# A change to a kernel

A Trainium2 kernel in raw Bass. Each change is traced through the code before it is run; then its result is given, and at the end why.

## The inputs

From the reference program:

~~~python
D_MODEL = 1024
BATCH = 1
SEQ = 256
DEPTH = 1
RET_HEADS = 4
RET_QK_DIM = 128
RET_V_DIM = 256
RET_CHUNK = 128
RET_QK_W = RET_HEADS * RET_QK_DIM
RET_V_W = RET_HEADS * RET_V_DIM
NA_HEADS = 8
NA_HEAD_DIM = 64
NA_W = NA_HEADS * NA_HEAD_DIM
GRID_W = 64
NA_WIN_ROWS = 8
NA_WIN_COLS = 16
NA_Q_BLOCK_COLS = 16
NA_K_BLOCK_COLS = 32
NA_REL_ROWS = 2 * NA_WIN_ROWS - 1
NA_REL_COLS = 2 * NA_WIN_COLS - 1
D_FF = 2816
RMS_EPS = 1e-6
ROPE_BASE = 10000.0
NEG_INF = -1e30
MIX_SPLITS = (RET_QK_W, RET_QK_W, RET_V_W, RET_V_W, NA_W, NA_W, NA_W, D_MODEL, D_MODEL)
MIX_IN_W = sum(MIX_SPLITS)
DEPTH_2 = 2
N_MIXERS = 2
N_MOBA_LAYERS = (DEPTH_2 + 1) // 2
N_DIFF_LAYERS = DEPTH_2 // 2
MOBA_HEAD_DIM = 64
MOBA_HEADS = D_MODEL // MOBA_HEAD_DIM
MOBA_BLOCK = 256
MOBA_TOPK = 3
MOBA_Q_CHUNK = 16
DIFF_HEAD_DIM = 64
DIFF_HEADS = D_MODEL // (2 * DIFF_HEAD_DIM)
DIFF_Q_BLOCK = 128
D_FF_2 = 4 * D_MODEL
ROPE_THETA = 500000.0
MOBA_ROT = MOBA_HEAD_DIM // 4
LN_EPS = 1e-5
def setup_inputs(seed=0):
    out = dict(first_inputs(seed))
    for name, value in second_inputs(seed + 1).items():
        if name != "x":
            out[name + "_2"] = value
    return out
def setup_inputs(seed=0):
    import zlib
    import numpy as np
    out = dict(_drawn_inputs(seed))
    spreads = {}
    factors = {'na_rel_bias': 8.0,
     'ffn2_post_norm': 3.357,
     'diff_lam_q1_2': 5.783,
     'diff_lam_k1_2': 4.168,
     'diff_lam_k2_2': 3.695,
     'diff_subln_g_2': 8.0}
    for name, (base, spread) in spreads.items():
        noise = np.random.default_rng([zlib.crc32(name.encode()), seed]).standard_normal(out[name].shape)
        drawn = base * np.exp(spread * noise) if base else spread * noise
        out[name] = __import__('jax').numpy.asarray(drawn.astype(out[name].dtype))
    for name, factor in factors.items():
        out[name] = (out[name] * factor).astype(out[name].dtype)
    return out
~~~

## The kernel

This version passes the check below. Parts that the changes do not touch are left out, as marked.

~~~python
from contextlib import ExitStack
from dataclasses import dataclass
from typing import Any
import math
import numpy as np
import concourse.bass as bass
from concourse import mybir
ALU = mybir.AluOpType
ACT = mybir.ActivationFunctionType
AX = mybir.AxisListType
F32 = mybir.dt.float32
F32R = mybir.dt.float32r
U32 = mybir.dt.uint32
I32 = mybir.dt.int32
P = 128
SEQ = 256
NT = SEQ // P
D = 1024
KD = D // P
BANK = 512
# ... lines 21 to 26 left out
UNIT = 2048
RING = 4
AHEAD = 3
RET_H, RET_DK, RET_DV = 4, 128, 256
NA_H, NA_D = 8, 64
GRID = 64
# ... lines 33 to 36 left out
HD = 64
RMS_EPS, LN_EPS, SUBLN_EPS = 1e-6, 1e-5, 1e-5
ALPHA = 4.0 ** 0.25
LAMBDA_INIT = 0.8 - 0.6 * math.exp(-0.3)
NEG = -1e30
MIX_COLS = {"rq": 0, "rk": 512, "rv": 1024, "rg": 2048, "nq": 3072, "nk": 3584, "nv": 4096,
            "gr": 4608, "gn": 5632}
MIX_BLOCKS = [("rq", 0), ("rk", 0), ("nq", 0), ("nk", 0), ("rv", 0), ("rv", 1), ("nv", 0), ("rg", 0), ("rg", 1),
              ("gr", 0), ("gr", 1), ("gn", 0), ("gn", 1)]
N_MIX = len(MIX_BLOCKS)
QKV_BLOCKS = [("q", 0), ("k", 0), ("v", 0), ("q", 1), ("k", 1), ("v", 1)]
QKV_COL = {"q": 0, "k": D, "v": 2 * D}
U_FFN1 = 0
U_MIX = U_FFN1 + 3 * N_FF
U_FFN2 = U_MIX + 2 * N_MIX + 2 + 4 + 4
U_MOBA = U_FFN2 + 3 * N_FF
U_MLP1 = U_MOBA + 2 * len(QKV_BLOCKS) + 4
U_DIFF = U_MLP1 + 4 * N_MLP
U_MLP2 = U_DIFF + 2 * len(QKV_BLOCKS) + 4
N_UNITS = U_MLP2 + 4 * N_MLP
B_FFN1, B_FFN2 = 0, N_FF
B_MLP1 = 2 * N_FF
B_MLP2 = B_MLP1 + N_MLP
PB_MIX, PB_MOBA = 0, N_MIX
PB_DIFF = N_MIX + len(QKV_BLOCKS)
S_FFN1, S_MIX, S_FFN2, S_MOBA, S_MLP1, S_DIFF, S_MLP2 = range(7)
LAST_UNIT = {S_FFN1: U_MIX - 1, S_MIX: U_FFN2 - 1, S_FFN2: U_MOBA - 1, S_MOBA: U_MLP1 - 1, S_MLP1: U_DIFF - 1,
             S_DIFF: U_MLP2 - 1, S_MLP2: N_UNITS - 1}
CH_START = 0
CH_MIX = 8
CH_NA, CH_RET, CH_MERGED = 16, 20, 28
CH_FFN2, CH_MOBA = 36, 44
CH_MOBA_O, CH_MLP1, CH_DIFF, CH_DIFF_O, CH_MLP2 = 52, 60, 68, 76, 84
# ... lines 70 to 80 stand in the diff
@dataclass
class Count:
    base: int
    per: int = 0
    turn: Any = None
    def __add__(self, n):
        return Count(self.base + n, self.per, self.turn)
    def value(self, scale=1, plus=0):
        v = self.base * scale + plus
        return v if self.turn is None else self.turn * (self.per * scale) + v
    def slot(self, ring=RING):
        assert self.turn is None or self.per % ring == 0
        return self.base % ring
class Steps:
    def __init__(self, sem):
        self.sem, self.n = sem, 0
    def inc(self, ins):
        ins.then_inc(self.sem, 1)
        self.n += 1
    def wait(self, eng):
        eng.wait_ge(self.sem, self.n)
def two_blocks_kernel(nc, d, out):
    with ExitStack() as ctx:
        def sb(name, shape, dt=F32):
            return ctx.enter_context(nc.sbuf_tensor(name, shape, dt))
        def sem(name):
            return ctx.enter_context(nc.semaphore(name))
        w_raw = sb("w_raw", [P, RING, UNIT])
        hi_w = sb("hi_w", [P, RING, UNIT], F32R)
        lo_w = sb("lo_w", [P, RING, UNIT], F32R)
        x = sb("x", [P, NT, D])
        xT_hi = sb("xT_hi", [P, KD, SEQ], F32R)
        xT_lo = sb("xT_lo", [P, KD, SEQ], F32R)
# ... lines 114 to 117 left out
        area = sb("area", [P, 13824])
# ... lines 119 to 123 left out
        c_act = sb("c_act", [P, KD])
        aff_a = sb("aff_a", [P, 4, KD])
        aff_b = sb("aff_b", [P, 4, KD])
# ... lines 127 to 178 left out
        o2 = part(8192, 2048, NT)
        probs = part(10240, 768)
        probs_w = part(11008, 384)
        rope2_t = [part(11392 + 128 * i, 128, NT) for i in range(4)]
        probsT = part(11904, 768)
        causal = part(12672, 3 * P)
        rot2 = part(13056, 4 * 8 * ROT).rearrange("p (c t n) -> p c t n", c=2, t=NT)
        vec_rows, adab_rows = area[0:96, 0:P], area[0:96, P:2 * P]
        rel = area[0:REL_USED * NA_H, 11264 - P:11264]
        mod_rows = piece_acc[0:96, 0, 0:P]
        row_a, row_g, row_b = (aux[:, i * D:(i + 1) * D] for i in range(3))
        relu_t = [aux[:, 1024 + 512 * i:1536 + 512 * i] for i in range(2)]
        rot1 = aux[:, 2048:2304].rearrange("p (c t n) -> p c t n", c=2, t=NT)
        rope1_t = [aux[:, 2304 + 256 * i:2560 + 256 * i] for i in range(4)]
        row_ffn = part(12288, D)
        squares_of = aux[:, 3584:4096].rearrange("p (t n) -> p t n", t=NT)
        affine = [aux[:, 3072 + SEQ * i:3072 + SEQ * (i + 1)] for i in range(2)]
        w_landed = [sem(f"w_landed{i}") for i in range(RING)]
        w_hi, w_lo, w_used = sem("w_hi"), sem("w_lo"), sem("w_used")
        act_done, hid_done = sem("act_done"), sem("hid_done")
        hidT, hidT_hi, hidT_lo = sem("hidT"), sem("hidT_hi"), sem("hidT_lo")
        tile0_done = sem("tile0_done")
        sq_done = sem("sq_done")
        norm_done = [sem("norm_done0"), sem("norm_done1")]
        shift_done = sem("shift_done")
        chunksT = sem("chunksT")
        ch_act, ch_lo = sem("ch_act"), sem("ch_lo")
        x_new = sem("x_new")
        xsq_done, rstd_x_done = sem("xsq_done"), sem("rstd_x_done")
        proj_out = sem("proj_out")
        rot_done, headT, headT_out = sem("rot_done"), sem("headT"), sem("headT_out")
        mod_landed = [sem("mod_landed0"), sem("mod_landed1")]
# ... lines 211 to 217 stand in the diff
        exponent_done, decay_done = sem("exponent_done"), sem("decay_done")
        ret_s, ret_p, ret_y, ret_sq, ret_out = (sem("ret_" + n) for n in ("scores", "probs", "sums", "squares", "out"))
        gate_rg, gated, half_merged, merged = sem("gate_rg"), sem("gated"), sem("half_merged"), sem("merged")
        rel_zero, rel_in, rel_out, bias_in, bias_done = (
            sem(n) for n in ("rel_zero", "rel_in", "rel_out", "bias_in", "bias_done"))
        at_s, at_m, at_e, at_w, at_t, at_p, at_sq, at_o, at_out = (
            sem("at_" + n) for n in ("scores", "max", "exp", "weights", "weightsT", "weightsT_out", "squares",
                                     "outputs", "outputs_out"))
        mod_fin, mod_T, mod_row, mod_st = sem("mod_fin"), sem("mod_T"), sem("mod_row"), sem("mod_st")
        x_fin, stored = sem("x_fin"), sem("stored")
        block = ctx.enter_context(nc.Block())
        def chunk_off(s, k):
            if s in (S_FFN1, S_FFN2, S_MLP1):
                return (6, 0)[k // 4] * BANK + (k % 4) * SEQ
            return k * SEQ
        @block.sync
        def _(sp):
            def slot_free(u):
                if u.turn is not None or u.base >= RING:
                    sp.wait_ge(w_lo, u.value(1, 1 - RING))
            def unit(u, src, k):
                slot_free(u)
                dst = w_raw[:, u.slot(), :].rearrange("p (k n) -> p k n", k=k)
                sp.dma_start(dst, src).then_inc(w_landed[u.slot()], 32)
            def swiglu_in(u, w, i, half):
                slot_free(u)
                dst = w_raw[:, u.slot(), :].rearrange("p (k g f) -> p k g f", k=4, g=2)
                for g in range(2):
                    src = w[:, 4 * half:4 * half + 4, g, bass.ds(i.value(FF_B), FF_B)]
                    sp.dma_start(dst[:, :, g, :], src).then_inc(w_landed[u.slot()], 16)
            def swiglu(u0, w_in, w_out):
                w_in = w_in.rearrange("(k p) (g f) -> p k g f", p=P, g=2)
                w_out = w_out.rearrange("(b k p) n -> p b k n", p=P, k=2)
                def out_unit(u, i):
                    slot_free(u)
                    dst = w_raw[:, u.slot(), :].rearrange("p (k n) -> p k n", k=2)
                    src = w_out[:, bass.ds(i.value(), 1), :, :].rearrange("p b k n -> p (b k) n")
                    sp.dma_start(dst, src).then_inc(w_landed[u.slot()], 32)
# ... lines 256 to 298 left out
            sp.dma_start(ident[:, :], d["ident"]).then_inc(ld_x, 16)
            for t in range(NT):
                sp.dma_start(x[:, t, :], d["x"][0, t * P:(t + 1) * P, :]).then_inc(ld_x, 16)
# ... lines 302 to 327 left out
        def _(pe):
            def three(dst, lhs_hi, lhs_lo, rhs_hi, rhs_lo, start, stop):
                pe.matmul(dst, lhs_hi, rhs_hi, start=start, stop=False)
                pe.matmul(dst, lhs_lo, rhs_hi, start=False, stop=False)
                return pe.matmul(dst, lhs_hi, rhs_lo, start=False, stop=stop)
# ... lines 333 to 369 left out
            def x_chunks(s, src):
                for t in range(NT):
                    if s >= 0:
                        pe.wait_ge(norm_done[t], s + 1)
                    for k in range(KD):
# ... lines 375 to 387 left out
            def piece_columns(p, i, col):
                pe.wait_ge(mod_step, p.value(KD, KD))
# ... lines 390 to 427 left out
                down_unit(Count(u0 + 3 * N_FF - 1), 0, False, True, tile0=True)
                pe.wait_ge(piece_out, p0 + N_FF + 1)
            def mlp(u0, b0, ch):
                def up(u, b, i, half, ch=None, busy=True):
                    if half == 0 and busy:
                        pair_free(b)
                    pair = 4 + 2 * (i % 2)
                    in_unit(u, xT, 4 * half, [pair, pair + 1], half == 0, half == 1, ch)
                def step(u, b, i, first=False):
                    up(u, b + 1, i + 1, 0, busy=not first)
                    hidden_T(b, i, 4)
                    up(u + 1, b + 1, i + 1, 1)
                    pe.wait_ge(hidT_lo, b.value(1, 1))
                    down_unit(u + 2, 0, first, False)
                    down_unit(u + 3, 2, False, False)
                for half in range(2):
                    up(Count(u0 + half), Count(b0), 0, half, ch, busy=False)
                step(Count(u0 + 2), Count(b0), 0, first=True)
                with pe.Fori(0, (N_MLP - 2) // 2) as turn:
                    for j in range(2):
                        step(Count(u0 + 6 + 4 * j, 8, turn), Count(b0 + 1 + j, 2, turn), 1 + j)
                last = Count(b0 + N_MLP - 1)
                hidden_T(last, N_MLP - 1, 4)
                pe.wait_ge(hidT_lo, last.value(1, 1))
                for t in range(NT):
                    down_unit(Count(u0 + 4 * N_MLP - 2), 0, False, False, tiles=[t])
                    down_unit(Count(u0 + 4 * N_MLP - 1), 2, False, True, tile0=True, tiles=[t])
            def proj(u0, pb, b, half, ch):
                if b >= 2 and half == 0:
                    pe.wait_ge(proj_out, pb + b - 1)
                pair = 4 + 2 * (b % 2)
                in_unit(Count(u0 + 2 * b + half), xT, 4 * half, [pair, pair + 1], half == 0, half == 1,
                        ch if b == 0 else None)
# ... lines 461 to 466 stand in the diff
            pe.wait_ge(ones_set, 1)
            swiglu(U_FFN1, B_FFN1, 0, CH_START)
            x_chunks(S_FFN1, x)
            def ret_scores(h):
                pe.wait_ge(headT_out, 3)
                if h >= 2:
                    pe.wait_ge(ret_p, h - 1)
                for m in range(NT):
                    off = (h % 2) * BANK + m * SEQ
                    mm = pe.matmul(ps[:, off:off + SEQ], kT[:, h, m * P:(m + 1) * P], qT[:, h, :],
                                   start=True, stop=True)
                mm.then_inc(ret_s, 1)
            def ret_outputs(h):
                pe.wait_ge(ret_p, h + 1)
                pe.wait_ge(proj_out, PB_MIX + 5 + h // 2)
                pe.wait_ge(headT_out, 4)
                if h >= 2:
                    pe.wait_ge(ret_out, h - 1)
                for t in range(NT):
                    for m in range(NT):
                        off = (2 + h % 2) * BANK + t * RET_DV
                        mm = pe.matmul(ps[:, off:off + RET_DV],
                                       ret_probs[h % 2][:, m * SEQ + t * P:m * SEQ + (t + 1) * P],
                                       v_nat[:, m, h * RET_DV:(h + 1) * RET_DV], start=m == 0, stop=m == NT - 1)
                mm.then_inc(ret_y, 1)
            def na_scores_of(h):
                pe.wait_ge(headT_out, 4)
                pe.wait_ge(ret_p, RET_H)
                if h >= 2:
                    pe.wait_ge(at_m, h - 1)
                row = slice(NA_D * (h % 2), NA_D * (h % 2) + NA_D)
                for t in range(NT):
# ... lines 499 to 553 left out
            chunks_of(y_nat, 0, KD, 0)
# ... lines 555 to 562 left out
            pe.wait_ge(ch_lo, CH_RET + KD)
# ... lines 564 to 584 left out
            def attention(u0, pb, hb, ab, ch, ch_o, diff):
# ... lines 586 to 603 left out
                def weights_T(c):
                    if diff:
                        pe.wait_ge(at_w, c + 1)
# ... lines 607 to 611 left out
                    src, n = (probs_w, 3) if diff else (probs, 6)
# ... lines 613 to 616 left out
                def outputs(c):
# ... lines 618 to 620 left out
                    n_e, width = (1, 2 * HD) if diff else (2, HD)
# ... lines 622 to 639 left out
                for slot, events in ATTENTION:
# ... lines 641 to 663 left out
        def _(act):
            def split_hi(u):
                if u.turn is None and u.base >= N_UNITS:
                    return
                act.wait_ge(w_landed[u.slot()], u_landed(u))
                if u.turn is not None or u.base >= RING:
                    act.wait_ge(w_used, u.value(1, 1 - RING))
                act.activation(hi_w[:, u.slot(), :], w_raw[:, u.slot(), :], ACT.Copy).then_inc(w_hi, 1)
# ... lines 672 to 674 left out
            def chunk_his(first, n, off, dst, dst0, scale=None):
                for k in range(n):
                    act.wait_ge(chunksT, first + (k | 1) + 1)
                    src = ps[:, off(k):off(k) + SEQ]
                    act.activation(dst[:, dst0 + k, :], src, ACT.Copy,
                                   scale=1.0 if scale is None else scale[:, k:k + 1]).then_inc(ch_act, 1)
            def chunk_affine(s, j):
                first = CH_AFTER[s]
                for k in range(KD):
# ... lines 684 to 711 left out
            def swiglu(u0, b0, n, between=None):
# ... lines 713 to 731 left out
                def step(u, b, i):
                    split_hi(u + AHEAD)
                    hidden_hi(b, i)
                    split_hi(u + (AHEAD + 1))
                    activation(b + 1, i + 1)
                    split_hi(u + (AHEAD + 2))
                split_hi(Count(u0 + AHEAD))
                act.wait_ge(rstd_x_done, n)
                split_hi(Count(u0 + AHEAD + 1))
# ... lines 741 to 749 left out
                split_hi(Count(u0 + 3 * N_FF - 1 + AHEAD))
            def mlp(u0, b0):
                def units(b, i, plus):
                    v = u0 + plus + 4 * i
                    return v if b.turn is None else b.turn * (4 * b.per) + v
                def activation(b, i):
                    act.wait_ge(w_used, units(b, i, 2 if i == 0 else 0))
                    if b.turn is not None or i >= 1:
                        act.wait_ge(hid_done, b.value())
                    pair = 4 + 2 * (i % 2)
                    act.activation(act_s, bank(pair, 2).rearrange("p (t n) -> p t n", t=NT), ACT.Relu)\
                       .then_inc(act_done, 1)
                def hidden_hi(b, i):
                    act.wait_ge(hidT, b.value(1, 1))
                    pair = 4 + 2 * (i % 2)
                    act.activation(hT_hi[:, :, :], bank(pair, 2).rearrange("p (c n) -> p c n", c=4),
                                   ACT.Copy).then_inc(hidT_hi, 1)
                def step(u, b, i):
                    split_hi(u + AHEAD)
                    hidden_hi(b, i)
                    split_hi(u + (AHEAD + 1))
                    activation(b + 1, i + 1)
                    split_hi(u + (AHEAD + 2))
                    split_hi(u + (AHEAD + 3))
                for half in range(2):
                    split_hi(Count(u0 + AHEAD + half))
                activation(Count(b0), 0)
                step(Count(u0 + 2), Count(b0), 0)
                with act.Fori(0, (N_MLP - 4) // 2) as turn:
                    for j in range(2):
                        step(Count(u0 + 6 + 4 * j, 8, turn), Count(b0 + 1 + j, 2, turn), 1 + j)
                for i in range(N_MLP - 3, N_MLP - 1):
                    step(Count(u0 + 2 + 4 * i), Count(b0 + i), i)
                hidden_hi(Count(b0 + N_MLP - 1), N_MLP - 1)
                for half in range(2):
                    split_hi(Count(u0 + 4 * N_MLP - 2 + AHEAD + half))
            def vector(dst, src):
# ... lines 787 to 798 stand in the diff
            swiglu(U_FFN1, B_FFN1, 1, small_vectors)
            out_squares(S_FFN1, 0)
            chunk_his(CH_MIX, KD, lambda k: chunk_off(S_FFN1, k), xT_hi, 0, vec_cols[:, C_MIX:C_MIX + KD])
            x_squares(S_FFN1, 2)
            def mix_out(b):
                name, j = MIX_BLOCKS[b]
                act.wait_ge(w_used, U_MIX + 2 * b + 2)
                if b == 0:
                    act.wait_ge(rstd_x_done, 2)
                if b in (2, 3):
                    act.wait_ge(headT, b - 1)
                if name == "rg" and j == 0:
                    act.wait_ge(ret_s, RET_H)
                if name == "gr":
                    act.wait_ge(gated, 2)
                if name == "gn":
                    act.wait_ge(ret_y, RET_H)
                func = {"rg": ACT.Silu, "gr": ACT.Sigmoid, "gn": ACT.Sigmoid}.get(name, ACT.Copy)
                col = slice(j * BANK, (j + 1) * BANK)
                for t in range(NT):
                    dst = {"rq": stage[0][:, t, :], "rk": stage[1][:, t, :], "nq": stage[0][:, t, :],
                           "nk": stage[1][:, t, :], "rv": v_nat[:, t, col], "nv": nv[:, t, :],
                           "rg": silu_rg[j][:, t, :], "gr": g_ret[:, t, col], "gn": g_na[:, t, col]}[name]
                    ins = act.activation(dst, bank(4 + 2 * (b % 2) + t), func, scale=rstd_x[:, t:t + 1])
                ins.then_inc(proj_out, 1)
            u = U_MIX
            for slot in range(2 * N_MIX):
                if slot % 2 == 0 and slot >= 2:
                    mix_out(slot // 2 - 1)
                if 0 <= slot - 16 < NA_H:
                    h = slot - 16
                    act.wait_ge(at_t, h + 1)
                    if h >= 2:
# ... lines 832 to 860 left out
                split_hi(Count(u + slot + AHEAD))
            mix_out(N_MIX - 1)
            chunk_his(CH_RET, KD, lambda k: k * SEQ, xT_hi, 0)
            for slot in range(2 * N_MIX, 2 * N_MIX + 5):
                split_hi(Count(u + slot + AHEAD))
            chunk_his(CH_MERGED, 4, lambda k: 6 * BANK + k * SEQ, hT_hi, 0)
            for slot in range(2 * N_MIX + 5, 2 * N_MIX + 8):
                split_hi(Count(u + slot + AHEAD))
            chunk_his(CH_MERGED + 4, 4, lambda k: k * SEQ, xT_hi, 4)
            for slot in range(2 * N_MIX + 8, 2 * N_MIX + 10):
                split_hi(Count(u + slot + AHEAD))
            out_squares(S_MIX, 4)
            chunk_his(CH_FFN2, KD, lambda k: chunk_off(S_MIX, k), xT_hi, 0, vec_cols[:, C_F2:C_F2 + KD])
# ... lines 874 to 879 left out
            def attention(u0, pb, hb, ab, ch_o, diff):
                def project_out(b):
# ... lines 882 to 886 left out
                    for t in range(NT):
                        dst = v2[:, t, j * BANK:(j + 1) * BANK] if name == "v" else stage2[n % 2][:, t, :]
                        ins = act.activation(dst, bank(4 + 2 * (b % 2) + t), ACT.Copy)
                    ins.then_inc(proj_out, 1)
                def weights_out(c):
                    act.wait_ge(at_t, ab + c + 1)
                    act.wait_ge(at_o, ab + c)
                    n = 3 * P if diff else 6 * P
                    act.activation(probsT[:, 0:n], ps[:, 2 * BANK:2 * BANK + n], ACT.Copy).then_inc(at_p, 1)
                def exps(c):
                    act.wait_ge(at_m, ab + c + 1)
                    if diff:
                        act.wait_ge(at_w, c)
# ... lines 900 to 917 left out
                for slot, events in ATTENTION:
# ... lines 919 to 931 left out
                    for event in before:
                        if event[0] == "O" and diff:
                            squares(int(event[1:]))
                    if slot is not None:
                        split_hi(Count(u0 + slot + AHEAD))
# ... lines 937 to 948 left out
        def _(vec):
# ... lines 950 to 953 left out
            def split_lo(u):
                if u.turn is None and u.base >= N_UNITS:
                    return
                vec.wait_ge(w_hi, u.value(1, 1))
                vec.tensor_tensor(lo_w[:, u.slot(), :], w_raw[:, u.slot(), :], hi_w[:, u.slot(), :].bitcast(F32),
                                  ALU.subtract).then_inc(w_lo, 1)
# ... lines 960 to 970 left out
            def chunk_splits(s):
                first = CH_AFTER[s]
                for k in range(KD):
# ... lines 974 to 977 left out
            def rsqrt(dst, src, n, scale, eps):
# ... lines 979 to 989 left out
                then(vec.scalar_tensor_tensor(out=dst, in0=h, scalar=1.5, in1=y, op0=ALU.add, op1=ALU.mult))
# ... lines 991 to 994 left out
            def rms_update(s, n, base, row, weight):
                vec.wait_ge(sq_done, NT * (n + 1))
                rsqrt(rstd[:, :], sq[:, :], NT, 1.0 / D, RMS_EPS)
                vec.wait_ge(ld_row, 16 * (n + 1))
# ... lines 999 to 1003 left out
            def layer_norm(s, n, base):
                for t in range(NT):
                    if t == 0:
                        vec.wait_ge(tile0_done, s + 1)
                        vec.wait_ge(ld_row, 16 * 3 * (n + 2))
# ... lines 1009 to 1037 left out
            def piece_half(p, half):
# ... lines 1039 to 1043 left out
                for k in range(4):
# ... lines 1045 to 1048 left out
                    else:
                        vec.wait_ge(mod_step, p.value(KD, c))
# ... lines 1051 to 1058 left out
            def swiglu(u0, b0, p0, between=None):
# ... lines 1060 to 1069 left out
                def step(u, b, i):
                    piece = b + (p0 - b0)
                    split_lo(u + AHEAD)
# ... lines 1073 to 1081 left out
                    split_lo(u + (AHEAD + 1))
# ... lines 1083 to 1085 left out
                    split_lo(u + (AHEAD + 2))
                    if i == 0:
                        piece_half(piece + 2, 1)
                split_lo(Count(u0 + AHEAD))
                piece_half(Count(p0), 0)
                split_lo(Count(u0 + AHEAD + 1))
# ... lines 1092 to 1102 left out
            def mlp(u0, b0):
# ... lines 1104 to 1108 left out
                def step(u, b, i):
                    split_lo(u + AHEAD)
                    hidden_lo(b, i, 4)
                    split_lo(u + (AHEAD + 1))
                    product(b + 1, i + 1)
                    split_lo(u + (AHEAD + 2))
                    split_lo(u + (AHEAD + 3))
                for half in range(2):
                    split_lo(Count(u0 + AHEAD + half))
                product(Count(b0), 0)
                step(Count(u0 + 2), Count(b0), 0)
                with vec.Fori(0, (N_MLP - 4) // 2) as turn:
                    for j in range(2):
                        step(Count(u0 + 6 + 4 * j, 8, turn), Count(b0 + 1 + j, 2, turn), 1 + j)
                for i in range(N_MLP - 3, N_MLP - 1):
                    step(Count(u0 + 2 + 4 * i), Count(b0 + i), i)
                hidden_lo(Count(b0 + N_MLP - 1), N_MLP - 1, 4)
                split_lo(Count(u0 + 4 * N_MLP - 2 + AHEAD))
            def small_vectors():
                vec.wait_ge(ld_const, CONST_LOADS)
                then(vec.tensor_scalar(dk[:, 5, :], decay[:, :], -1.0, None, ALU.mult))
                vec.tensor_tensor(dk[:, 0, :], decay[:, :], dk[:, 5, :], ALU.max).then_inc(small_in, 1)
                for i in range(2):
                    then(vec.tensor_tensor(lam_prod[:, :], lam_in[:, 2 * i, :], lam_in[:, 2 * i + 1, :], ALU.mult))
                    ins = vec.tensor_reduce(lam[:, i:i + 1], lam_prod[:, :], AX.X, ALU.add)
                    if i == 0:
                        then(ins)
                ins.then_inc(small_in, 1)
                vec.wait_ge(small_exp, 2)
                z, s, w, acc, tmp = dk[:, 1, :], dk[:, 2, :], dk[:, 3, :], dk[:, 4, :], dk[:, 5, :]
                then(vec.tensor_scalar(tmp, z, 2.0, None, ALU.add))
                then(vec.reciprocal(tmp, tmp))
                then(vec.tensor_tensor(s, z, tmp, ALU.mult))
                then(vec.tensor_tensor(w, s, s, ALU.mult))
                then(vec.tensor_scalar(acc, w, 1.0 / 17, None, ALU.mult))
                for odd in (15, 13, 11, 9, 7, 5, 3):
                    then(vec.scalar_tensor_tensor(out=acc, in0=acc, scalar=1.0 / odd, in1=w, op0=ALU.add, op1=ALU.mult))
                then(vec.scalar_tensor_tensor(out=acc, in0=acc, scalar=1.0, in1=s, op0=ALU.add, op1=ALU.mult))
                then(vec.tensor_scalar(tmp, decay[:, :], 0.0, None, ALU.min))
                then(vec.scalar_tensor_tensor(out=decay[:, :], in0=acc, scalar=-2.0, in1=tmp, op0=ALU.mult, op1=ALU.add))
# ... lines 1149 to 1159 stand in the diff
            swiglu(U_FFN1, B_FFN1, 0, small_vectors)
            rms_update(S_FFN1, 0, 0, row_ffn, 0.5)
            chunk_los(CH_MIX, KD, lambda k: chunk_off(S_FFN1, k), xT_hi, xT_lo, 0, vec_cols[:, C_MIX:C_MIX + KD])
            split_lo(Count(U_MIX + AHEAD - 1))
            x_factor(2)
            vec.wait_ge(ld_tab, 16 * 3)
            for slot in range(2 * N_MIX):
                if 0 <= slot - 15 < NA_H:
                    h = slot - 15
                    vec.wait_ge(at_s, h + 1)
                    vec.wait_ge(bias_done, h + 1)
                    if h == 0:
                        vec.wait_ge(ret_y, RET_H)
                    else:
                        vec.wait_ge(at_e, h)
                    then(vec.scalar_tensor_tensor(out=na_scores, in0=bank(h % 2), scalar=NA_D ** -0.5,
                                                  in1=bias[h % 2].rearrange("p t n -> p (t n)"),
                                                  op0=ALU.mult, op1=ALU.add))
                    then(vec.tensor_reduce(top[:, 1, :], na_scores.rearrange("p (t n) -> p t n", t=NT), AX.X, ALU.max))
                    vec.tensor_scalar(top[:, 0, :], top[:, 1, :], -1.0, None, ALU.mult).then_inc(at_m, 1)
                if slot in (2, 4):
                    n = slot // 2 - 1
                    vec.wait_ge(proj_out, PB_MIX + n + 1)
                    if n == 1:
                        vec.wait_ge(rot_done, 1)
                    for t in range(NT):
                        rows = stage[n][:, t, :].rearrange("p (h c n) -> p h c n", h=RET_H, c=2)
                        a, b = rows[:, :, 0, :], rows[:, :, 1, :]
                        cos, sin = (rot1[:, i, t, :].unsqueeze(1).broadcast_to([P, RET_H, 64]) for i in range(2))
                        tm = [rope1_t[i].rearrange("p (h n) -> p h n", h=RET_H) for i in range(4)]
                        vec.tensor_tensor(tm[0], a, cos, ALU.mult)
                        vec.tensor_tensor(tm[1], b, sin, ALU.mult)
                        vec.tensor_tensor(tm[2], a, sin, ALU.mult)
# ... lines 1193 to 1243 left out
                split_lo(Count(U_MIX + slot + AHEAD))
# ... lines 1245 to 1248 left out
            chunk_los(CH_RET, KD, lambda k: k * SEQ, xT_hi, xT_lo, 0)
            split_lo(Count(u + AHEAD))
            for n in range(2):
# ... lines 1252 to 1255 left out
                split_lo(Count(u + n + 1 + AHEAD))
            split_lo(Count(u + 3 + AHEAD))
# ... lines 1258 to 1264 left out
            split_lo(Count(u + 4 + AHEAD))
            chunk_los(CH_MERGED, 4, lambda k: 6 * BANK + k * SEQ, hT_hi, hT_lo, 0)
            split_lo(Count(u + 5 + AHEAD))
            merge(1)
            split_lo(Count(u + 6 + AHEAD))
            split_lo(Count(u + 7 + AHEAD))
            chunk_los(CH_MERGED + 4, 4, lambda k: k * SEQ, xT_hi, xT_lo, 4)
            split_lo(Count(u + 8 + AHEAD))
            rms_update(S_MIX, 1, 4, row_a, 1.0)
            chunk_los(CH_FFN2, KD, lambda k: chunk_off(S_MIX, k), xT_hi, xT_lo, 0, vec_cols[:, C_F2:C_F2 + KD])
            split_lo(Count(U_FFN2 + AHEAD - 1))
# ... lines 1276 to 1281 left out
            ln_g = vec_cols[:, C_LNG:C_LNG + 4 * KD].rearrange("p (j k) -> p j k", k=KD)
            ln_b = vec_cols[:, C_LNB:C_LNB + 4 * KD].rearrange("p (j k) -> p j k", k=KD)
            vec.tensor_copy(aff_a[:, 0, :], mods[:, 0, 1, :])
            then(vec.tensor_copy(aff_b[:, 0, :], mods[:, 0, 0, :]))
            for j in range(1, 4):
                layer, g = (0, 3) if j == 1 else (1, 3 * (j - 2))
                vec.tensor_tensor(aff_a[:, j, :], ln_g[:, j - 1, :], mods[:, layer, g + 1, :], ALU.mult)
                then(vec.tensor_tensor(aff_b[:, j, :], ln_b[:, j - 1, :], mods[:, layer, g + 1, :], ALU.mult))
                ins = vec.tensor_tensor(aff_b[:, j, :], aff_b[:, j, :], mods[:, layer, g, :], ALU.add)
            ins.then_inc(mod_fin, 1)
            rms_update(S_FFN2, 2, 0, row_ffn, 0.5)
            chunk_splits(S_FFN2)
            split_lo(Count(U_MOBA + AHEAD - 1))
            def attention(u0, pb, hb, ab, ch_o, diff):
                def rotate(n):
                    buf = stage2[n % 2]
                    vec.wait_ge(proj_out, pb + 3 * (n // 2) + n % 2 + 1)
                    if n == 0:
                        vec.wait_ge(ld_tab, 16 * 5)
                    vec.wait_ge(rot_done, hb - 2 + n)
                    rows = buf.rearrange("p t (h n) -> p t h n", n=HD)
                    a, b = rows[:, :, :, 0:ROT], rows[:, :, :, ROT:2 * ROT]
                    cos, sin = (rot2[:, i, :, :].rearrange("p t (h n) -> p t h n", n=ROT) for i in range(2))
                    tm = [r.rearrange("p t (h n) -> p t h n", n=ROT) for r in rope2_t]
                    vec.tensor_tensor(tm[0], a, cos, ALU.mult)
                    vec.tensor_tensor(tm[1], b, sin, ALU.mult)
                    vec.tensor_tensor(tm[2], a, sin, ALU.mult)
                    then(vec.tensor_tensor(tm[3], b, cos, ALU.mult))
                    vec.tensor_tensor(a, tm[0], tm[1], ALU.subtract)
                    vec.tensor_tensor(b, tm[2], tm[3], ALU.add).then_inc(rot_done, 1)
                def heads_out(n):
                    vec.wait_ge(headT, hb + n + 1)
                    if diff and n == 1:
                        vec.wait_ge(x_new, 2 * NT)
                    dst = [q2T[0], k2T[0], q2T[1], k2T[1]][n]
                    vec.tensor_copy(dst, bank(0, 2).rearrange("p (c n) -> p c n", c=4)).then_inc(headT_out, 1)
# ... lines 1318 to 1324 stand in the diff
                    mask = causal[:, :].unsqueeze(1).broadcast_to([P, 2, 3 * P])
                    then(vec.scalar_tensor_tensor(out=dst, in0=src, scalar=HD ** -0.5, in1=mask, op0=ALU.mult,
                                                  op1=ALU.add))
                    vec.tensor_reduce(top[:, :, 0], dst[:, :, 0:P], AX.X, ALU.max)
                    then(vec.tensor_reduce(top[:, :, 1], dst[:, :, P:3 * P], AX.X, ALU.max))
                    vec.tensor_scalar(top[:, :, :], top[:, :, :], -1.0, None, ALU.mult).then_inc(at_m, 1)
                def combine(c):
                    vec.wait_ge(at_e, ab + c + 1)
                    vec.wait_ge(at_t, ab + c)
                    then(vec.reciprocal(inv[:, :], total[:, c % 2, :]))
                    then(vec.tensor_scalar(inv[:, 2:4], inv[:, 2:4], lam[:, 0:1], None, ALU.mult))
                    tiles = [slice(0, P), slice(P, 3 * P)]
                    for t in range(NT):
                        ins = vec.tensor_scalar(probs_w[:, tiles[t]], probs[:, tiles[t]], inv[:, t:t + 1], None, ALU.mult)
                    then(ins)
                    for t in range(NT):
                        second = probs[:, 3 * P:6 * P][:, tiles[t]]
                        ins = vec.scalar_tensor_tensor(out=probs_w[:, tiles[t]], in0=second, scalar=inv[:, 2 + t:3 + t],
                                                       in1=probs_w[:, tiles[t]], op0=ALU.mult, op1=ALU.add)
                    ins.then_inc(at_w, 1)
                def outputs(c):
                    off = 3 * BANK + SEQ
                    if diff:
                        vec.wait_ge(at_sq, c + 1)
                        ins = vec.tensor_tensor(o2[:, :, c * P:(c + 1) * P],
                                                ps[:, off:off + NT * P].rearrange("p (t n) -> p t n", t=NT),
                                                subln[:, :].unsqueeze(1).broadcast_to([P, NT, P]), ALU.mult)
                        if c % 4 == 3:
                            then(ins)
                            rsqrt(head_rstd[:, :], head_sq.rearrange("p c t -> p (c t)"), 4 * NT, 1.0 / P, SUBLN_EPS)
                            four = o2[:, :, (c - 3) * P:(c + 1) * P].rearrange("p t (c n) -> p t c n", c=4)
                            factor = head_rstd.rearrange("p (c t) -> p t c", t=NT).unsqueeze(3)
                            ins = vec.tensor_tensor(four, four, factor.broadcast_to([P, NT, 4, P]), ALU.mult)
# ... lines 1358 to 1368 left out
                for slot, events in ATTENTION:
                    for event in before:
                        if event[0] == "T":
                            n = int(event[1:])
                            base = 4 * BANK if n == 0 else 0
                            chunk_los(ch_o + 4 * n, 4, lambda k: base + k * SEQ, xT_hi, xT_lo, 4 * n)
                    for event in before:
                        if event[0] == "S":
                            scores(int(event[1:]))
                    for event in before:
                        n = int(event[1:])
                        if event[0] == "O":
                            outputs(n)
                        if event[0] == "H":
                            heads_out(n)
                    if slot in (2, 4, 8, 10):
                        rotate((2, 4, 8, 10).index(slot))
                    for event in before:
                        if event[0] == "S" and diff:
                            combine(int(event[1:]))
                    if slot is not None and slot < 15:
                        split_lo(Count(u0 + slot + AHEAD))
                    before = events
            attention(U_MOBA, PB_MOBA, 4, NA_H, CH_MOBA_O, False)
            layer_norm(S_MOBA, 0, 4)
            chunk_splits(S_MOBA)
            split_lo(Count(U_MLP1 + AHEAD - 1))
            mlp(U_MLP1, B_MLP1)
            layer_norm(S_MLP1, 1, 0)
            chunk_splits(S_MLP1)
            split_lo(Count(U_DIFF + AHEAD - 1))
            attention(U_DIFF, PB_DIFF, 8, NA_H + 8, CH_DIFF_O, True)
            layer_norm(S_DIFF, 2, 4)
            chunk_splits(S_DIFF)
            split_lo(Count(U_MLP2 + AHEAD - 1))
            mlp(U_MLP2, B_MLP2)
# ... lines 1405 to 1410 stand in the diff
                pool.dma_start(dst, src).then_inc(ld_const, 16)
            const(decay[:, 0:RET_H], d["ret_decay_fwd"].to_broadcast([P, RET_H]))
            const(decay[:, RET_H:2 * RET_H], d["ret_decay_bwd"].to_broadcast([P, RET_H]))
            for i, name in enumerate(("diff_lam_q1_2", "diff_lam_k1_2", "diff_lam_q2_2", "diff_lam_k2_2")):
                const(lam_in[:, i, :], d[name].to_broadcast([P, HD]))
            const(subln[:, :], d["diff_subln_g_2"].to_broadcast([P, P]))
            const(na_mask[:, :], d["na_mask"])
            def row(dst, src):
                pool.dma_start(dst, src.to_broadcast([P, D])).then_inc(ld_row, 16)
            def modulation(layer):
                w = d["ada_w_2"][layer].rearrange("(k p) n -> p k n", p=P)
                p0 = layer * (N_PIECE // 2)
                def piece(p, i):
                    for half in range(2):
                        if p.turn is not None or p.base >= 1:
                            pool.wait_ge(mod_step, p.value(KD, 4 * half + 4 - KD))
                        dst = aux[:, half * UNIT:(half + 1) * UNIT].rearrange("p (k n) -> p k n", k=4)
                        src = w[:, 4 * half:4 * half + 4, bass.ds(i.value(BANK), BANK)]
                        pool.dma_start(dst, src).then_inc(mod_landed[half], 16)
                piece(Count(p0), Count(0))
                with pool.Fori(0, N_PIECE // 2 - 1) as turn:
                    piece(Count(p0 + 1, 1, turn), Count(1, 1, turn))
            row(row_ffn, d["ffn1_post_norm"])
            modulation(0)
            pool.wait_ge(rel_zero, 1)
            pad = GRID - 1 - REL_C // 2
            for h in range(NA_H):
                pool.dma_start(rel[h * REL_USED:(h + 1) * REL_USED, pad:pad + REL_C],
                               d["na_rel_bias"][0, h, 8 - GRID_R:7 + GRID_R, :]).then_inc(rel_in, 16)
            pool.wait_ge(rel_in, 16 * NA_H)
            pool.dma_start(rel_dram.rearrange("r (q c) -> r q c", c=P),
                           rel.unsqueeze(1).broadcast_to([REL_USED * NA_H, GRID, P])).then_inc(rel_out, 16)
            pool.wait_ge(rel_out, 16)
            def bias_of(h):
                if h >= 2:
                    pool.wait_ge(at_m, h - 1)
                for r in range(GRID_R):
# ... lines 1448 to 1450 left out
                    dst = bias[h % 2][rows, r // 2, :].rearrange("p (k c) -> p k c", c=GRID)
                    pool.dma_start(dst, src).then_inc(bias_in, 16)
# ... lines 1453 to 1456 left out
            pool.wait_ge(mod_step, KD * N_PIECE // 2)
            row(row_a, d["mix_post_norm"])
            for i in range(2):
                pool.dma_start(relu_t[i], d["relu_t"][i]).then_inc(ld_tab, 16)
            pool.dma_start(rot1.rearrange("p c t n -> p (c t n)"), d["rot1"]).then_inc(ld_tab, 16)
# ... lines 1462 to 1467 left out
            pool.dma_start(causal, d["causal"]).then_inc(ld_tab, 16)
            pool.dma_start(rot2.rearrange("p c t n -> p (c t n)"), d["rot2"]).then_inc(ld_tab, 16)
# ... lines 1470 to 1472 left out
            for n, s in enumerate((S_MOBA, S_MLP1, S_DIFF, S_MLP2)):
                layer, j = n // 2, n % 2
                r0 = 48 * layer + 24 * j + 16
                row(row_a, mod_dram[r0:r0 + KD, :].rearrange("k p -> (k p)").unsqueeze(0))
                row(row_g, d["ln_g_2"][layer, j:j + 1, :])
                row(row_b, d["ln_b_2"][layer, j:j + 1, :])
                if s == S_MLP2:
                    continue
                for t in range(NT):
                    pool.wait_ge(norm_done[t], s + 1)
                    pool.wait_ge(ld_row, 16 * 3 * (n + 2))
# ... lines 1484 to 1521 left out
~~~

## The check

Each version is built for the chip and then run in the instruction-level simulator with its race detector on. The run must end, and the outputs must be finite and agree with the reference within bounds. A version can fail by a data race, a semaphore race, a deadlock, NaN or inf, wrong values, a read of memory that it has not written, or a refusal by the build. The simulator fills memory that was never written with NaN and refuses most reads of bytes that still belong to an earlier tile.

## Change 1, to the kernel above

~~~diff
--- before.py
+++ after.py
@@ -70,11 +70,11 @@
 CH_AFTER = {-1: CH_START, S_FFN1: CH_MIX, S_MIX: CH_FFN2, S_FFN2: CH_MOBA, S_MOBA: CH_MLP1, S_MLP1: CH_DIFF,
             S_DIFF: CH_MLP2}
 C_F1, C_MIX, C_F2, C_C, C_LNG, C_LNB = 0, 8, 16, 24, 32, 64
-VEC_LOADS = 16 * 7
+VEC_LOADS, VEC_LOADS_2 = 16 * 4, 16 * 3
 CONST_LOADS = 16 * 8
-ATTENTION = [(0, []), (1, []), (2, ["H0"]), (3, []), (4, ["H1"]), (5, ["S0"]), (6, ["W0", "S1"]),
-             (7, ["O0", "W1", "S2"]), (8, ["O1", "W2", "S3"]), (9, ["O2", "W3", "H2"]), (10, ["O3", "H3"]),
-             (11, ["T0", "S4"]), (12, ["W4", "S5"]), (13, ["O4", "W5", "S6"]), (None, ["O5", "W6", "S7"]),
+ATTENTION = [(0, []), (1, []), (2, ["H0"]), (3, []), (4, ["H1"]), (5, ["S0"]), (6, ["S1", "W0"]),
+             (7, ["S2", "O0", "W1"]), (8, ["S3", "O1", "W2"]), (9, ["O2", "W3", "H2"]), (10, ["O3", "H3"]),
+             (11, ["T0", "S4"]), (12, ["S5", "W4"]), (13, ["S6", "O4", "W5"]), (None, ["S7", "O5", "W6"]),
              (None, ["O6", "W7"]), (None, ["O7"]), (None, ["T1"]), (14, []), (15, [])]
 N_PIECE = 24
 LOOP_STEPS = 4
@@ -211,7 +211,7 @@
         mod_step = sem("mod_step")
         piece_cols, piece_out = sem("piece_cols"), sem("piece_out")
         vec_step, act_step, pool_step = sem("vec_step"), sem("act_step"), sem("pool_step")
-        ld_x, ld_vec, ld_const, ld_row, ld_tab = sem("ld_x"), sem("ld_vec"), sem("ld_const"), sem("ld_row"), sem("ld_tab")
+        ld_x, ld_vec, ld_vec2, ld_const, ld_row, ld_tab = sem("ld_x"), sem("ld_vec"), sem("ld_vec2"), sem("ld_const"), sem("ld_row"), sem("ld_tab")
         ones_set = sem("ones_set")
         vecT, vec_out, c_done = sem("vecT"), sem("vec_out"), sem("c_done")
         small_exp, small_in = sem("small_exp"), sem("small_in")
@@ -461,6 +461,7 @@
             pe.wait_ge(ld_x, 16 * (NT + 1))
             x_chunks(-1, x)
             pe.wait_ge(ld_vec, VEC_LOADS)
+            pe.wait_ge(ld_vec2, VEC_LOADS_2)
             pe.transpose(ps[:, 6 * BANK:6 * BANK + 96], vec_rows[:, :], ident[0:96, 0:96])
             pe.transpose(ps[:, 7 * BANK:7 * BANK + 96], adab_rows[:, :], ident[0:96, 0:96]).then_inc(vecT, 1)
             pe.wait_ge(vec_out, 1)
@@ -787,12 +788,10 @@
                 act.dma_start(dst, src).then_inc(ld_vec, 16)
             for col, name in ((C_F1, "ffn1_pre_norm"), (C_MIX, "mix_pre_norm"), (C_F2, "ffn2_pre_norm"), (C_C, "c_2")):
                 vector(vec_rows[col:col + KD, :], d[name].rearrange("o (k p) -> (o k) p", p=P))
-            vector(vec_rows[C_LNG:C_LNG + 4 * KD, :], d["ln_g_2"].rearrange("l j (k p) -> (l j k) p", p=P))
-            vector(vec_rows[C_LNB:C_LNB + 4 * KD, :], d["ln_b_2"].rearrange("l j (k p) -> (l j k) p", p=P))
-            vector(adab_rows[:, :], d["ada_b_2"].rearrange("l (k p) -> (l k) p", p=P))
+            split_hi(Count(0))
             act.wait_ge(vec_out, 1)
             chunk_his(CH_START, KD, lambda k: chunk_off(-1, k), xT_hi, 0, vec_cols[:, C_F1:C_F1 + KD])
-            for u in range(AHEAD):
+            for u in range(1, AHEAD):
                 split_hi(Count(u))
             x_squares(-1, 1)
             act.activation(c_act[:, :], vec_cols[:, C_C:C_C + KD], ACT.Silu).then_inc(c_done, 1)
@@ -1149,11 +1148,12 @@
                 then(vec.tensor_tensor(lam[:, 0:1], lam[:, 3:4], lam[:, 2:3], ALU.subtract))
                 then(vec.tensor_scalar(lam[:, 0:1], lam[:, 0:1], -LAMBDA_INIT, None, ALU.add))
                 then(vec.tensor_scalar(subln[:, :], subln[:, :], 1.0 - LAMBDA_INIT, None, ALU.mult))
+            split_lo(Count(0))
             vec.wait_ge(vecT, 1)
             then(vec.tensor_copy(vec_cols[:, :], ps[:, 6 * BANK:6 * BANK + 96]))
             vec.tensor_copy(adab_cols[:, :], ps[:, 7 * BANK:7 * BANK + 96]).then_inc(vec_out, 1)
             chunk_los(CH_START, KD, lambda k: chunk_off(-1, k), xT_hi, xT_lo, 0, vec_cols[:, C_F1:C_F1 + KD])
-            for u in range(AHEAD):
+            for u in range(1, AHEAD):
                 split_lo(Count(u))
             x_factor(1)
             vec.wait_ge(c_done, 1)
@@ -1318,7 +1318,9 @@
                 def scores(c):
                     vec.wait_ge(at_s, ab + c + 1)
                     vec.wait_ge(at_e, ab + c)
-                    if not diff:
+                    if diff:
+                        vec.wait_ge(at_w, c)
+                    else:
                         vec.wait_ge(at_t, ab + c)
                     src = bank(0, 2).rearrange("p (e n) -> p e n", e=2)[:, :, 0:3 * P]
                     dst = probs.rearrange("p (e n) -> p e n", e=2)
@@ -1405,6 +1407,11 @@
             layer_norm(S_MLP2, 3, 0)
         @block.gpsimd
         def _(pool):
+            def vector(dst, src):
+                pool.dma_start(dst, src).then_inc(ld_vec2, 16)
+            vector(vec_rows[C_LNG:C_LNG + 4 * KD, :], d["ln_g_2"].rearrange("l j (k p) -> (l j k) p", p=P))
+            vector(vec_rows[C_LNB:C_LNB + 4 * KD, :], d["ln_b_2"].rearrange("l j (k p) -> (l j k) p", p=P))
+            vector(adab_rows[:, :], d["ada_b_2"].rearrange("l (k p) -> (l k) p", p=P))
             pool.memset(ones[:, :], 1.0).then_inc(ones_set, 1)
             pool.memset(rel[:, :], 0.0).then_inc(rel_zero, 1)
             def const(dst, src):
~~~

### Trace

1. Hunks in order.
   - `VEC_LOADS` becomes 64 and `VEC_LOADS_2` is 48. `ATTENTION` moves each `S(c+1)` ahead of `W(c)` in slots 6, 7, 8, 12, 13 and the first `None`.
   - Semaphore `ld_vec2` is added.
   - PE gains `pe.wait_ge(ld_vec2, VEC_LOADS_2)`.
   - ACT loses three vector DMAs and gains `split_hi(Count(0))` before the `vec_out` wait; its later loop starts at 1.
   - DVE gets the matching `split_lo(Count(0))` before `vecT`.
   - DVE `scores(c)` waits `at_w >= c` in the diff layer.
   - GpSimd issues the three moved DMAs into `vec_rows` and `adab_rows` (columns 0:256 of `area`).

2. Are all rows still loaded and counted? ACT fills rows 0..31 with four DMAs at 16 each, which gives 64. GpSimd fills rows 32..63, 64..95 and all of `adab_rows`, which gives 48. The PE transposes read all 96 rows after waiting for both full totals. The Trainium skill's page "DMA: Bandwidth & Descriptors" says that only the full count means that all the data landed, and here each sum is the exact total of its semaphore. The source and destination dtypes are those of the old HWDGE loads, and SWDGE may do plain copies. Closed by the two adjacent waits.

3. Does the new DMA issuer collide with GpSimd's first work? `pool.memset(rel[:, :], 0.0)` writes area columns 11136..11263, while the DMAs write columns 0..255. `ones` is its own tensor. The DMAs wait on nothing, so `ones_set`, `rel_zero` and the constants are only issued a little later. No overlap and no cycle.

4. Can the early split of unit 0 hang? ACT issues its four DMAs first, then waits on `w_landed[0]`. For unit 0 `slot_free` waits for nothing (base 0 < 4). SP's issue lines around the units are left out, so a wait on `vec_out` there cannot be excluded by sight; none is printed. The activation then raises `w_hi` to 1. DVE `split_lo(Count(0))` waits `w_hi >= 1`, raises `w_lo` to 1, then waits `vecT`. PE reaches `vecT` from `ld_x`, `ld_vec`, `ld_vec2`, and none of these needs DVE. ACT then waits `vec_out`, which DVE produces next. The chain has no loop.

5. Do the counts stay in order? Units 0, then 1 and 2 (`range(1, AHEAD)` with AHEAD 3), then `split_hi(Count(u0 + AHEAD))`, which is unit 3. Each unit is split once. Unit 4 is loaded once `w_lo >= 1`, which follows DVE's read of raw slot 0 and, through `w_hi`, ACT's. ACT overwrites `hi_w` slot 0 only after `w_used >= 1`. An earlier `w_lo` frees the slot earlier and legally. The variable `u` still ends at 2 and is rebound afterwards (`u = U_MIX` on ACT).

6. Does the list order alter DVE's order? DVE filters `before` by letter: T, S, then O/H, then combine after rotate. The members of every slot are the same, and O keeps its place relative to H. DVE is unchanged. ACT's loop is partly left out; the printed part filters by letter as well. The PE loop is left out too; it is taken to issue in list order, which is the case where the edit matters.

7. PE order was S0, W0, S1, O0, W1, S2, O1, W2, S3. It becomes S0, S1, W0, S2, O0, W1, S3, O1, W2. Could it deadlock? Take MoBA. S1 needs DVE `scores(0)`, which is done after S0. W0 needs `exps(0)`, which needs `scores(0)` only. DVE `scores(1)` waits `at_s` ab+2 (S1), `at_e` ab+1, and `at_t` ab+1 (W0): all issued in slot 6. S2 in slot 7 needs at most `scores(1)`. `scores(2)` waits `at_t` ab+2, that is W1, still in slot 7, before S3 of slot 8. At the end, S7 needs `scores(6)`, whose `at_t` ab+6 is W5 from slot 13. No cycle.

8. Same for the diff layer. `scores(1)` waits `at_w >= 1`, raised by `combine(0)`, which DVE issued in the previous iteration, after `at_e` and `at_t` ab+0. At c = 0 the wait is for 0. In a middle trip, `scores(4)` waits for 4, raised by `combine(3)`, and at c = 7 for `combine(6)`. PE W1 waits `at_w >= 2` from `combine(1)`, which needs `exps(1)` and `at_t` ab+1 (W0). Progress is kept.

9. Which orders did `at_s` carry that it carries no longer? Formerly S(c) followed W(c-1), so `at_s` ab+c+1 implied that the previous weights had been read. MoBA reuse of `probs` is held by `vec.wait_ge(at_t, ab + c)`. In the diff layer W reads `probs_w`, and `combine(c)` waits `at_t` ab+c before rewriting it. `probs` itself is read by `combine(c-1)`, covered by the new `at_w` wait. `top` is read by `exps(c-1)`, covered by `at_e`.

10. Does bank 3 lose an order? MoBA W writes 768 columns from 2*BANK, so bank 2 and half of bank 3; outputs sit at 3*BANK+SEQ, the same bank. The PSUM page of the Trainium skill says that TensorE writing and VectorE reading one bank and quadrant together is an error. W1 against DVE `outputs(0)`: DVE runs `scores(2)` first, and that waits `at_t` ab+2, W1 complete. Order kept. In the diff layer that implication does go, since `scores(2)` no longer implies W1. There W writes 3*P = 384 columns, all in bank 2, while `outputs` and the squares use bank 3. ACT's `weights_out` reads bank 2 after `at_t`. No shared bank.

11. Banks 0 and 1: S1 overwrites scores that DVE `scores(0)` reads. In the old order, W0 before S1 already waited on `at_e` or `at_w`, so the PE scores function might have leaned on that. Its wait lines are left out. The NA counterpart prints an explicit `pe.wait_ge(at_m, h - 1)`, sized to its two banks, which suggests but does not prove an `at_m` wait here. This one stays open. H2 in slot 9 still follows W3, which waits for chunk 3's results, so the head transposes keep their order.

12. ACT `weights_out(c)` waits `at_t` ab+c+1 and `at_o` ab+c; W and O keep their mutual order W0, O0, W1, O1, so `probsT` and bank 3 on the PE side see the same sequence. O1 against `outputs(0)` never had help from S, because S2 asked only for `scores(1)`, while `outputs(0)` comes after `scores(2)`.

13. Weighing: no printed line gives a fault. The arithmetic is the same, only reordered. The riskiest new access is S(c+1) writing banks 0 and 1 before W(c), which rests on the unprinted `at_m` wait. The riskiest one visible is DVE rewriting `probs` in the diff layer, closed by `vec.wait_ge(at_w, c)`. If it failed, a race on banks 0 and 1 would be the likeliest. The forecast is a pass.

Verdict before the run: it passes the check (chance of passing: 85 in 100).

### Result

The version passed the check.

## Why change 1 passed

A near version failed with a data race:

~~~text
RaceCondition: Single-core race (core 0)
WRITE(area) without proper synchronization with prior op READ(area) which is DVE instruction #950, but this WRITE is only synchronized with DVE instructions through #949.
Prior Instruction I-9163 : DVE TensorScalarPtr wait:S[vec_step]>=266 out=[dt.float32@area_set+11008:[[13824, 128], [1, 128]]] in=[dt.float32@area_set+10624:[[13824, 128], [1, 128]], dt.float32@inv_set+2:[[4, 128], [1, 1]], dt.float32@area_set+11008:[[13824, 128], [1, 128]]] op0=AluOpType.mult reverse0=False op1=AluOpType.add reverse1=False apply_transpose=False is_tensor_scalar_addr=False is_scalar_tensor_tensor=True is_tensor_tensor_scan=False negate_second_output=False 
[cut]
~~~

From that version to this one:

~~~diff
--- before.py
+++ after.py
@@ -1319,5 +1319,7 @@
                     vec.wait_ge(at_s, ab + c + 1)
                     vec.wait_ge(at_e, ab + c)
-                    if not diff:
+                    if diff:
+                        vec.wait_ge(at_w, c)
+                    else:
                         vec.wait_ge(at_t, ab + c)
                     src = bank(0, 2).rearrange("p (e n) -> p e n", e=2)[:, :, 0:3 * P]
~~~

The risky access is the diff layer's `scores(c)`, which rewrites `probs` (area column 10240 on) after `combine(c-1)` has read it. Before the `ATTENTION` reorder, PE ran W(c-1) before S(c). W waits `pe.wait_ge(at_w, c + 1)`, so `at_s` also told DVE that `combine(c-1)` had finished. With S(c) ahead of W(c-1), `at_s` reaches back only to W(c-2). `at_e` does not replace it, because `exps(c-1)` waits only `at_w` of c-1. The new `vec.wait_ge(at_w, c)` restores the order.

The near version has the reorder but not that wait. Its message names a read at area+10624, which is 10240 + 384, with scalar `inv`+2 and output 11008 (`probs_w`). That is the t = 0 `scalar_tensor_tensor` of `combine`. The unordered WRITE is not named; it is likely the `dst` write in `scores`. DVE's known progress ended at #949, one instruction short of the reader #950.

The rule comes from the message, which names the DVE read, and from the repair, which adds the wait in front of DVE's write: a later DVE write of bytes that an earlier DVE instruction reads needs a wait that covers that read, or an explicit drain, between them. `at_w` is raised by the t = 1 instruction that follows the reader. Whether the missing wait would harm a chip was not run. The Trainium skill's VectorE page measures a same-engine read after write.

The trace in hindsight. Step 9 decided it: it asked which orders `at_s` no longer carries, found `probs` read by `combine(c-1)`, and closed it with the new `at_w` wait. Step 8 showed that the wait cannot deadlock. Step 11 rested on left-out wait lines for banks 0 and 1, and step 4 on SP's left-out issue lines; step 6 took the left-out PE loop to issue in list order and the left-out part of the ACT loop to follow the printed pattern, and step 10 placed the unprinted squares in bank 3. The pass settles those doubts for the simulator only; it does not show which unseen line orders the PE score writes against DVE's reads. Step 13 ranked banks 0 and 1 as the riskiest and `probs` as the riskiest visible access. The near run shows that the second was a real race without its wait.

To carry over. When a producer's instructions are reordered, list for each semaphore which earlier completions it used to imply, and check that every buffer reuse that leaned on them, same-engine reuse included, has its own wait.
